# A change to a kernel

A Trainium2 kernel in Tile. Each change is traced through the code before it is run; then its result is given, and at the end why.

## The inputs

From the reference program:

~~~python
D_MODEL = 1024
BATCH = 1
SEQ = 1024
DEPTH = 1
CONV_WIDTH = D_MODEL
CONV_K = 3
N_Q_HEADS = 16
N_KV_HEADS = 4
HEAD_DIM = 64
ATTN_WIDTH = N_Q_HEADS * HEAD_DIM
KV_WIDTH = N_KV_HEADS * HEAD_DIM
WINDOW = 128
BLOCK = 128
N_BRANCHES = 2
EPS = 1e-6
NEG_INF = -1e30
IN_SIZES = (CONV_WIDTH, CONV_WIDTH, CONV_WIDTH, CONV_WIDTH,
            ATTN_WIDTH, KV_WIDTH, KV_WIDTH, ATTN_WIDTH,
            N_BRANCHES * D_MODEL)
IN_COLS = sum(IN_SIZES)
SPLIT_POINTS = tuple(int(c) for c in np.cumsum(IN_SIZES)[:-1])
N_MEM = 256
MIX_WIDTH = D_MODEL
POOL_WIDTH = MIX_WIDTH // 2
POOL_GROUPS = 4
POOL_GROUP_DIM = POOL_WIDTH // POOL_GROUPS
POOL_WINDOWS = (2, 4, 8, 16)
GLA_VALUE_WIDTH = MIX_WIDTH - POOL_WIDTH
GLA_KEY_WIDTH = GLA_VALUE_WIDTH // 2
GLA_HEADS = 4
GLA_DK = GLA_KEY_WIDTH // GLA_HEADS
GLA_DV = GLA_VALUE_WIDTH // GLA_HEADS
GLA_GATE_RANK = 16
GLA_GATE_NORMALIZER = 16.0
GLA_CHUNK = 64
OFF_Q = POOL_WIDTH
OFF_K = OFF_Q + GLA_KEY_WIDTH
XATTN_HEADS = 4
def setup_inputs(seed=0):
    out = dict(first_inputs(seed))
    for name, value in second_inputs(seed + 1).items():
        if name != "x":
            out[name + "_2"] = value
    return out
def setup_inputs(seed=0):
    import zlib
    import numpy as np
    out = dict(_drawn_inputs(seed))
    spreads = {}
    factors = {'q_norm_g': 8.0,
     'k_norm_g': 8.0,
     'sinks': 25.643,
     'gate_b': 8.0,
     'gk_b_2': 3.309,
     'gla_norm_w_2': 3.01,
     'norm_xattn_w_2': 8.0,
     'norm_mem_w_2': 7.201,
     'ffn_conv_b_2': 46.766,
     'norm_ffn_w_2': 8.0}
    for name, (base, spread) in spreads.items():
        noise = np.random.default_rng([zlib.crc32(name.encode()), seed]).standard_normal(out[name].shape)
        drawn = base * np.exp(spread * noise) if base else spread * noise
        out[name] = __import__('jax').numpy.asarray(drawn.astype(out[name].dtype))
    for name, factor in factors.items():
        out[name] = (out[name] * factor).astype(out[name].dtype)
    return out
~~~

## The kernel

This version passes the check below. Parts that the changes do not touch are left out, as marked.

~~~python
import numpy as np
from contextlib import ExitStack
import concourse.bass as bass
import concourse.tile as tile
from concourse import mybir
F32 = mybir.dt.float32
F32R = mybir.dt.float32r
U8 = mybir.dt.uint8
AF = mybir.ActivationFunctionType
ALU = mybir.AluOpType
AX = mybir.AxisListType
P = 128
D = 1024
NT = 1024
HT = 512
KT = 8
EPS = 1e-6
DFF = 2816
NFF = DFF // P
FF_GROUPS = ((0, 7), (7, 14), (14, 18), (18, 22))
POOL_WINDOWS = (2, 4, 8, 16)
VEC = {}
def _vec_layout():
    n = 0
    for name, w in (
        ("norm_g", 8), ("gate_b", 16), ("conv_w", 24), ("q_norm_g", 1), ("k_norm_g", 1),
        ("norm_mix", 8), ("pool_scale", 4), ("gk_b", 2), ("gla_norm", 1),
        ("norm_x", 8), ("norm_mem", 8), ("norm_ffn", 8),
        ("ffn_w", 132), ("ffn_b", 44), ("norm_fin", 8), ("sinks", 16),
    ):
        VEC[name] = n
        n += w
    VEC["_n"] = n
_vec_layout()
def _page_names():
# ... lines 36 to 45 left out
    names += [("wo", m) for m in range(KT)]
    names += [("glow",)]
    for p in range(2):
        names += [("q2", p), ("k2", p), ("v2", p, 0), ("v2", p, 1)]
    names += [("r2", i) for i in range(4)]
    names += [("p2", i) for i in range(4)]
# ... lines 52 to 61 left out
PAGES = _page_names()
PAGE = {n: i for i, n in enumerate(PAGES)}
def _stream():
    st = [("v", 0), ("v", 1)]
# ... lines 66 to 74 left out
    st += [("wo", m) for m in range(KT)] * 2
    st += [("glow",), ("p2", 0)]
    for p in range(2):
        st += [("q2", p), ("k2", p), ("v2", p, 0), ("v2", p, 1)]
    st += [("r2", 0), ("r2", 1), ("p2", 1), ("p2", 2), ("r2", 2), ("p2", 3), ("r2", 3)]
    st += [("wo2", m) for m in range(KT)] * 2
# ... lines 81 to 84 left out
    for g, (a, b) in enumerate(FF_GROUPS):
        for f in range(a, b):
            st += [("fg", f), ("fv", f)]
            if f == a and g in (1, 2):
                st += [("fd", g - 1, m) for m in range(KT)]
    st += [("fd", 2, m) for m in range(KT)]
    st += [("fd", 3, m) for m in range(KT)]
    return st
PAGE_COLS = {"glow": 128}
def build(tc, wp, vec, xT, memT, gk2, pw, cst, out, dbg=None):
    nc = tc.nc
    es = ExitStack()
    with es:
        _body(es, tc, nc, wp, vec, xT, memT, gk2, pw, cst, out, dbg)
def _body(es, tc, nc, wp, vec, xT, memT, gk2, pw, cst, out, dbg):
    cpool = es.enter_context(tc.tile_pool(name="cpool", bufs=1))
    wpool = es.enter_context(tc.tile_pool(name="wpool", bufs=2))
    hpool = es.enter_context(tc.tile_pool(name="hpool", bufs=64))
    gpool = es.enter_context(tc.tile_pool(name="gpool", bufs=8))
    tpool = es.enter_context(tc.tile_pool(name="tpool", bufs=8))
    spool = es.enter_context(tc.tile_pool(name="spool", bufs=4))
    psum = es.enter_context(tc.tile_pool(name="psum", bufs=1, space=bass.MemoryType.PSUM))
    es.enter_context(tc.manual_schedule())
    V, S, G, T = nc.vector, nc.scalar, nc.gpsimd, nc.tensor
    cnt = [0]
    def nm(s):
        cnt[0] += 1
        return f"{s}_{cnt[0]}"
    def hp(s, dt=F32, shape=(P, HT)):
        return hpool.tile(list(shape), dt, name=nm(s), tag="hp")
    def tp(s, dt=F32, shape=(P, HT)):
        return tpool.tile(list(shape), dt, name=nm(s), tag="tp")
    def pg(s, dt=F32, shape=(P, NT)):
        return gpool.tile(list(shape), dt, name=nm(s), tag="pg")
    def sm(s, shape, bufs=4):
        return spool.tile(list(shape), F32, name=nm(s), tag=s, bufs=bufs)
    def ps(tag, shape=(P, HT)):
        return psum.tile(list(shape), F32, name=nm("ps" + tag), tag=tag,
                         bufs={"mm": 3, "s": 2, "t": 2, "o": 1}[tag])
    def f(ap):
        return ap.bitcast(F32)
    def dump(name, ap):
        if dbg is not None and name in dbg:
            nc.sync.dma_start(dbg[name], ap)
    side = []
    def tick():
        W.flush()
        for g in list(side):
            if next(g, StopIteration) is StopIteration:
                side.remove(g)
    def drain():
        while side:
            tick()
    ident = cpool.tile([P, P], F32, name="ident")
    blk2 = cpool.tile([P, 2, 32], F32, name="blk2")
    mC = cpool.tile([P, P], F32, name="mC")
    ones = mC[:, 64:128]
    iC = cpool.tile([P, 2, P], U8, name="iC")
    rcnt = cpool.tile([P, 4, 16], F32, name="rcnt")
    vt = cpool.tile([P, VEC["_n"]], F32, name="vt")
    gkw = cpool.tile([16, 256], F32, name="gkw")
    nsink = cpool.tile([P, 16], F32, name="nsink")
    mhalf = cpool.tile([P, 8], F32, name="mhalf")
    def col(name, i=0, n=1):
        c = VEC[name] + i
        return vt[:, c:c + n]
    class Page:
        def __init__(self, his, los):
            self.his, self.los, self.n = his, los, 1024 // len(his)
        def __call__(self, c, n):
            i, c = c // self.n, c % self.n
            return self.his[i][:, c:c + n], self.los[i][:, c:c + n]
    class Weights:
        def __init__(self):
            self.names = _stream()
            self.raw, self.cut = {}, {}
            self.late = []
            self.nd = self.ns = self.ng = 0
        def dma(self):
            if self.nd < len(self.names):
                name = self.names[self.nd]
                n = ncols(name)
                raw = wpool.tile([P, 1024], F32, name=nm("wr"), tag="wr")
                nc.sync.dma_start(raw[:, :n], wp[PAGE[name], :, :n])
                self.raw[self.nd] = raw
                self.nd += 1
        def pf(self, spare=False):
            if self.ns < len(self.names):
                if self.ns >= self.nd:
                    self.dma()
                n = ncols(self.names[self.ns])
                raw = self.raw.pop(self.ns)
                if spare:
                    his = [hp("wsh", F32R) for _ in range(n // HT)]
                    los = [hp("wsl", F32R) for _ in range(n // HT)]
                    for i in range(n // HT):
                        c = slice(i * HT, (i + 1) * HT)
                        S.copy(his[i], raw[:, c])
                        self.late.append((los[i], raw[:, c], his[i]))
                else:
                    hi = wpool.tile([P, 1024], F32R, name=nm("wh"), tag="wh")
                    S.copy(hi[:, :n], raw[:, :n])
                    lo = wpool.tile([P, 1024], F32R, name=nm("wl"), tag="wl")
                    self.late.append((lo[:, :n], raw[:, :n], hi[:, :n]))
                    his, los = [hi], [lo]
                self.cut[self.ns] = Page(his, los)
                self.ns += 1
                while self.nd < min(self.ns + 2, len(self.names)):
                    self.dma()
        def flush(self):
            for lo, raw, hi in self.late:
                V.tensor_tensor(lo, raw, f(hi), ALU.subtract)
            self.late = []
        def get(self, name, pf=True, deep=False):
            assert self.names[self.ng] == name, (self.names[self.ng], name)
            if self.ns == self.ng:
                self.pf()
            self.flush()
            while pf and self.ns <= self.ng + (2 if deep else 1):
                self.pf(spare=deep and self.ns % 2 == 1)
            w = self.cut.pop(self.ng)
            self.ng += 1
            return w
    W = Weights()
    def ncols(name):
        if name[0] == "fd":
            a, b = FF_GROUPS[name[1]]
            return (b - a) * P
        return PAGE_COLS.get(name[0], 1024)
    def split(src, s, lo_in=None, eng=V):
        hi, lo = hp(s + "h", F32R), (lo_in or hp)(s + "l", F32R)
        S.copy(hi, src)
        eng.tensor_tensor(lo, src, f(hi), ALU.subtract)
        return hi, lo
    def mm3(out_ap, lh, ll, rh, rl, first, last):
        T.matmul(out_ap, lh, rh, start=first, stop=False)
        T.matmul(out_ap, lh, rl, start=False, stop=False)
        T.matmul(out_ap, ll, rh, start=False, stop=last)
    def dense(w, act, h, n=HT, msz=P, mid=None):
        o = ps("mm", (P, n))
        k = len(act)
        for kt in range(k):
            ah, al = act[kt][h]
            mm3(o[:msz], *w(kt * msz, msz), ah, al, kt == 0, kt == k - 1)
            if kt == k // 2 - 1:
                tick()
                if mid is not None:
                    mid()
        return o
    def both(name, act, evac):
        w = W.get(name)
        for h in range(2):
            evac(dense(w, act, h), h)
            tick()
    def first_two(na, nb, act, ea, eb):
        a = W.get(na)
        ea(dense(a, act, 0), 0)
        tick()
        b = W.get(nb, pf=False)
        eb(dense(b, act, 0), 0)
        tick()
# ... lines 246 to 251 left out
    def tokmajor(w, act, width, evac, halves=(0, 1)):
        for h in halves:
            for t2 in range(2):
                os_ = [ps("mm", (P, width)) for _ in range(2)]
                for half in range(2):
                    for i in range(2):
                        tk = slice((t2 * 2 + i) * P, (t2 * 2 + i + 1) * P)
                        for k in range(4):
                            kt = half * 4 + k
                            ah, al = act[kt][h]
                            mm3(os_[i], ah[:, tk], al[:, tk], *w[half](k * width, width), kt == 0, kt == KT - 1)
                        if half == 1:
                            evac(os_[i], h, t2 * 2 + i)
                    tick()
                    if half == 0 and t2 == 1 and h == 1:
                        W.pf()
    class Norm:
        def __init__(self):
            self.acc = None
        def add(self, x, eng=V):
            sq = tp("sq")[:, :x.shape[-1]]
            S.activation(sq, x, AF.Square)
            if self.acc is None:
                self.acc = sq
            else:
                eng.tensor_tensor(self.acc, self.acc, sq, ALU.add)
    def rstd_cols(sqs, nt, width, tag="t"):
        st = ps(tag, (P, 4, 64))
        for i, sq in enumerate(sqs):
            for t in range(nt):
                T.matmul(st[:, t, :], sq[:, t * P:(t + 1) * P], ones, start=i + t == 0, stop=i == len(sqs) - 1,
                         skip_group_check=True)
        ms = sm("ms", (P, 8))
        V.tensor_scalar(ms[:, :nt], st[:, :nt, 63], 1.0 / width, EPS, ALU.mult, ALU.add)
        rs = sm("rs", (P, 8))
        G.tensor_tensor(rs[:, :nt], ms[:, :nt], mhalf[:, :nt], ALU.pow)
        return rs
    def bcast_cols(rs, nt, tag="t"):
        R = ps(tag)
        for t in range(nt):
            T.matmul(R[:, t * P:(t + 1) * P], rs[:, t:t + 1].to_broadcast([P, P]), ident, start=True, stop=True)
        return R
    class Splits:
        def __init__(self, pool=False):
            self.due, self.n, self.pool = None, 0, pool
        def add(self, src, dst, s, lo_in=None):
            hi, lo = hp(s + "h", F32R), (lo_in or hp)(s + "l", F32R)
            S.copy(hi, src)
            dst[0], dst[1] = hi, lo
            self.flush()
            self.due = (lo, src, hi)
        def flush(self):
            if self.due is not None:
                lo, src, hi = self.due
                eng = G if self.pool and self.n % 2 else V
                eng.tensor_tensor(lo, src, f(hi), ALU.subtract)
                self.n += 1
                self.due = None
    def norm_thread(sqs, src, gname, h, nxt, fast, wait=1):
# ... lines 311 to 316 left out
        R = bcast_cols(rs, 4)
        sp = Splits(pool=fast)
        for kt in range(KT):
# ... lines 320 to 329 left out
    def grid(n):
        return [[None, None] for _ in range(n)]
    xs = grid(KT)
    def load_x(h, kt, eng=nc.sync):
        xs[kt][h] = hp("x")
        eng.dma_start(xs[kt][h], xT[kt, :, h * HT:(h + 1) * HT])
# ... lines 336 to 347 left out
    for kt in range(KT):
        load_x(1, kt)
    nc.gpsimd.dma_start(mC, cst[:, 128:256])
    nc.gpsimd.dma_start(ident, cst[:, 0:128])
    G.memset(mhalf, -0.5)
    G.memset(blk2, 0.0)
# ... lines 354 to 358 left out
    def raw_split(kt, h):
        x, g = xs[kt][h], col("norm_g", kt)
        hi, lo = hp("xrh", F32R), hp("xrl", F32R)
        S.activation(hi, x, AF.Copy, scale=g)
        V.scalar_tensor_tensor(lo, x, g, f(hi), ALU.mult, ALU.subtract)
        nrms[h].add(x, V if h and kt % 2 else G)
        hR[kt][h] = (hi, lo)
    def k_split(i):
        for p in range(2):
            wk[p].append(split(wkr[p, i], "wk"))
    def x_thread(h):
        rx[h] = rstd_cols([nrms[h].acc], 4, D, "o")
        for _ in range(3):
            yield
        R = bcast_cols(rx[h], 4, "s")
        yield
        sp = Splits(pool=True)
        for kt in range(KT):
            t = tp("xn")
            V.scalar_tensor_tensor(t, xs[kt][h], col("norm_g", kt), R, ALU.mult, ALU.mult)
            hT[kt][h] = [None, None]
            sp.add(t, hT[kt][h], "xn")
            if kt % 2:
                yield
        sp.flush()
    kp = [(pg("kh", F32R), pg("kl", F32R)) for _ in range(2)]
    wk = [[], []]
    def k_mm(o, p, kt, h):
        wh, wl = wk[p][kt // 4]
        c = slice(kt % 4 * P, kt % 4 * P + P)
        mm3(o, wh[:, c], wl[:, c], *hR[kt][h], kt == 0, kt == KT - 1)
    def k_dense(h):
        os_ = [ps("mm") for _ in range(2)]
        if h == 0:
            for kt in range(KT):
                for p in range(2):
                    k_mm(os_[p], p, kt, h)
            for p in range(2):
                k_evac(os_[p], p, h)
        else:
            for p in range(2):
                for kt in range(KT):
                    k_mm(os_[p], p, kt, h)
                    if kt == 3:
                        tick()
                k_evac(os_[p], p, h)
                tick()
    def k_evac(o, p, h):
        kh, kl = kp[p]
        sq = tp("ksq")
        S.activation(sq, o, AF.Square)
        kg = tp("kg")
        V.tensor_scalar(kg, o, col("k_norm_g"), None, ALU.mult)
        def thread():
            yield
            if p:
                yield
            st = ps("t", (P, 4, 64))
            for t in range(4):
                T.matmul(st[:, t, :], sq[:, t * P:(t + 1) * P], blk2.rearrange("p a b -> p (a b)"), start=True, stop=True)
            yield
            ms, r2 = sm("ms", (P, 8)), sm("r2", (P, 4))
            V.scalar_tensor_tensor(r2, rx[h][:, :4], 1.0 / 64, rx[h][:, :4], ALU.mult, ALU.mult)
            V.tensor_tensor(ms.rearrange("p (a b) -> p a b", b=2), st[:, :, 0:64:32],
                            r2[:, :, None].to_broadcast([P, 4, 2]), ALU.mult)
            V.tensor_scalar(ms, ms, EPS, None, ALU.add)
            rs = sm("rs", (P, 8))
            G.tensor_tensor(rs, ms, mhalf, ALU.pow)
            G.tensor_tensor(rs.rearrange("p (a b) -> p a b", b=2), rs.rearrange("p (a b) -> p a b", b=2),
                            rx[h][:, :4, None].to_broadcast([P, 4, 2]), ALU.mult)
            yield
            rb = tp("rb")
            V.tensor_copy(rb.rearrange("p (a b) -> p a b", b=64), rs[:, :, None].to_broadcast([P, 8, 64]))
            yield
            yield
            R = ps("t")
            for t in range(4):
                T.matmul(R[:, t * P:(t + 1) * P], rb[:, t * P:(t + 1) * P], ident, start=True, stop=True)
            yield
            V.tensor_tensor(kg, kg, R, ALU.mult)
            sl = slice(h * HT, (h + 1) * HT)
            S.copy(kh[:, sl], kg)
            V.tensor_tensor(kl[:, sl], kg, f(kh[:, sl]), ALU.subtract)
        side.insert(0, thread())
    vv = [(pg("vh", F32R, (P, 4, 256)), pg("vl", F32R, (P, 4, 256))) for _ in range(2)]
    def v_evac(o, h, t):
        vh, vl = vv[h]
        r = rx[h][:, t:t + 1]
        S.activation(vh[:, t, :], o, AF.Copy, scale=r)
        V.scalar_tensor_tensor(vl[:, t, :], o, r, f(vh[:, t, :]), ALU.mult, ALU.subtract)
    def second_half():
        for kt in range(KT):
            raw_split(kt, 1)
            if kt % 2:
                yield
        yield
        yield
        yield from x_thread(1)
    k_split(0)
    for kt in range(4):
        raw_split(kt, 0)
    k_split(1)
    for kt in range(4, KT):
        raw_split(kt, 0)
    wv = [W.get(("v", 0)), W.get(("v", 1), pf=False)]
    nc.gpsimd.dma_start(rcnt, cst[:, 386:450].rearrange("p (a b) -> p a b", a=4))
    iCf = tp("iCf", shape=(P, 2, P))
    nc.gpsimd.dma_start(iCf, cst[:, 450:706].rearrange("p (a b) -> p a b", a=2))
    nc.gpsimd.dma_start(gkw, gk2)
    k_dense(0)
    side.append(second_half())
    side.append(x_thread(0))
    tokmajor(wv, hR, 256, v_evac, (0,))
    k_dense(1)
    V.tensor_copy(iC, iCf)
    V.tensor_scalar(nsink, col("sinks", 0, 16), -1.0, None, ALU.mult)
    tokmajor(wv, hR, 256, v_evac, (1,))
    oT = [[[None, None] for _ in range(4)] for _ in range(2)]
    def z_evac(p, j):
        def run(o, h):
            t = hp("o")
            S.activation(t, o, AF.Silu)
            oT[p][j][h] = t
        return run
    for p in range(2):
        for j in range(4):
            if (p, j) == (0, 0):
                first_two(("z", 0, 0), ("z", 0, 1), hT, z_evac(0, 0), z_evac(0, 1))
            elif (p, j) != (0, 1):
                both(("z", p, j), hT, z_evac(p, j))
    qT = {}
    rqt = {}
    def q_group(p, h):
        rq = spool.tile([P, 4, 4, 2], F32, name=nm("rq"), tag="rq", bufs=3)
        rqt[p, h] = rq
        for j in range(4):
            w = W.get(("q", p, j), pf=False)
            o = dense(w, hT, h, mid=W.pf)
            tick()
            sq = tp("qsq")
            S.activation(sq, o, AF.Square)
            qh, ql = hp("qh", F32R), hp("ql", F32R)
            S.activation(qh, o, AF.Copy, scale=col("q_norm_g"))
            V.scalar_tensor_tensor(ql, o, col("q_norm_g"), f(qh), ALU.mult, ALU.subtract)
            qT[p, j, h] = (qh, ql)
            def stats(sq=sq, j=j):
                st = ps("t", (P, 4, 64))
                for t in range(4):
                    T.matmul(st[:, t, :], sq[:, t * P:(t + 1) * P], blk2.rearrange("p a b -> p (a b)"), start=True, stop=True)
                ms = sm("ms", (P, 8))
                V.tensor_scalar(ms.rearrange("p (a b) -> p a b", b=2), st[:, :, 0:64:32], 1.0, 64 * EPS, ALU.mult, ALU.add)
                G.tensor_tensor(rq[:, :, j, :], ms.rearrange("p (a b) -> p a b", b=2),
                                mhalf.rearrange("p (a b) -> p a b", b=2), ALU.pow)
                return
                yield
            side.append(stats())
    class Unit:
        def __init__(self, p, h, b, par):
            self.p, self.h, self.b, self.par = p, h, b, par
            self.n = 4 * h + b
            self.rows = slice(par * 64, par * 64 + 64)
            self.qc = slice(b * P, (b + 1) * P)
        def scores(self):
            p, n, h, par = self.p, self.n, self.h, self.par
            kh, kl = kp[p]
            rows, qc = self.rows, self.qc
            pr = tp("pr", shape=(P, 4, P))
            c0 = 0 if n else P
            kc = slice((n - 1) * P + c0, (n + 1) * P)
            if n == 0:
                G.memset(pr, -1e30)
            for half in range(2):
                s = ps("s", (P, 2, 256))
                for jj in range(2):
                    qh, ql = qT[p, half * 2 + jj, h]
                    mm3(s[:, jj, c0:], qh[rows, qc], ql[rows, qc], kh[rows, kc], kl[rows, kc], True, True)
                hs = slice(2 * half, 2 * half + 2)
                if n:
                    S.copy(pr[:, hs, :], s[:, :, 0:P])
                V.copy_predicated(pr[:, hs, :], iC[:, 0:1, :].to_broadcast([P, 2, P]), s[:, :, P:])
            rq = rqt[p, h]
            g = 2 * p + par
            mx = sm("mx", (P, 4))
            V.tensor_reduce(mx, pr, axis=AX.X, op=ALU.max, negate=True)
            V.tensor_tensor(mx, mx, rq[:, self.b, :, par], ALU.mult)
            nmx = sm("nmx", (P, 4))
            V.tensor_tensor(nmx, mx, nsink[:, g * 4:g * 4 + 4], ALU.min)
            sd = sm("sd", (P, 4))
            V.tensor_tensor(sd, nmx, col("sinks", g * 4, 4), ALU.add)
            self.pr, self.nmx, self.sd = pr, nmx, sd
        def expo(self):
            S.activation(self.sd, self.sd, AF.Exp)
            den = sm("den", (P, 4))
            rq = rqt[self.p, self.h]
            for j in range(4):
                S.activation(self.pr[:, j, :], self.pr[:, j, :], AF.Exp, bias=self.nmx[:, j:j + 1],
                             scale=rq[:, self.b, j, self.par:self.par + 1], accum_out=den[:, j:j + 1])
            self.den = den
        def finish(self):
            pr, den = self.pr, self.den
            V.tensor_tensor(den, den, self.sd, ALU.add)
            V.reciprocal(den, den)
            V.tensor_tensor(pr, pr, den[:, :, None].to_broadcast([P, 4, P]), ALU.mult)
        def turn(self):
            pt = ps("t", (P, 4, P))
            for j in range(4):
                T.transpose(pt[:, j, :], self.pr[:, j, :], ident)
            ch, cl = tp("pch", F32R, (P, 4, P)), tp("pcl", F32R, (P, 4, P))
            S.copy(ch, pt)
            V.tensor_tensor(cl, pt, f(ch), ALU.subtract)
            ops = []
            p, n = self.p, self.n
            vc = slice(p * P, (p + 1) * P)
            if n:
                ph, pl = tp("pph", F32R, (P, 4, P)), tp("ppl", F32R, (P, 4, P))
# ... lines 574 to 585 left out
        def values(self):
            o = ps("o")
            k = len(self.ops)
            for i, (a0, a1, b0, b1) in enumerate(self.ops):
                mm3(o, a0, a1, b0.rearrange("p a b -> p (a b)"), b1.rearrange("p a b -> p (a b)"), i == 0, i == k - 1)
            for j in range(4):
                t = oT[self.p][j][self.h]
                V.tensor_tensor(t[self.rows, self.qc], t[self.rows, self.qc], o[self.rows, j * P:(j + 1) * P], ALU.mult)
    osp = grid(KT)
    def attention():
# ... lines 596 to 599 left out
        for i in range(n + 3):
# ... lines 601 to 608 left out
            if i < n:
                units[i].scores()
            if i >= n - 6 and todo:
                j, h = todo.pop(0)
                osp[j][h] = split(oT[0][j][h], "o")
# ... lines 614 to 627 left out
    def gb_evac(m, fn):
        t = pg("mg")
        mg.append(t)
        def run(o, h):
            S.activation(t[:, h * HT:(h + 1) * HT], o, fn, bias=col("gate_b", 8 + m))
        return run
    for m in range(4):
# ... lines 635 to 638 left out
    def ao_evac(m):
        def run(o, h):
            sl = slice(h * HT, (h + 1) * HT)
            V.tensor_tensor(mg[m][:, sl], mg[m][:, sl], o, ALU.mult)
        return run
# ... lines 644 to 650 left out
    for c in range(KT):
        cs, accs, prev = [], [], []
        w0, w1, w2 = (col("conv_w", k * 8 + c) for k in range(3))
        def cc_evac(o, h):
            t = tp("cc")
            S.copy(t, o)
            cs.append(t)
        def cv_evac(o, h):
            cv = tp("cvp", shape=(P, HT + 2))
            if h == 0:
                G.memset(cv[:, 0:2], 0.0)
# ... lines 662 to 670 left out
        def cz_evac(o, h):
            t = tp("csz")
            S.activation(t, o, AF.Silu)
            V.tensor_tensor(accs[h], accs[h], t, ALU.mult)
        def cb_evac(o, h):
            V.tensor_tensor(accs[h], accs[h], o, ALU.mult)
            yc[c][h] = split(accs[h], "yc")
# ... lines 678 to 683 left out
    def mg_split(m, h):
        mgs[m][h] = split(mg[m][:, h * HT:(h + 1) * HT], "mg")
    def mg_thread(h, n):
        for m in range(n):
            mg_split(m, h)
            if m % 2:
                yield
    for m in range(KT):
        sg = []
        def ga_evac(o, h):
            t = tp("ga")
            S.activation(t, o, AF.Sigmoid, bias=col("gate_b", m))
            sg.append(t)
        def co_evac(o, h):
            sl = slice(h * HT, (h + 1) * HT)
            V.tensor_tensor(sg[h], sg[h], o, ALU.mult)
            V.tensor_tensor(mg[m][:, sl], mg[m][:, sl], sg[h], ALU.add)
            if m == KT - 1 and h == 0:
                mg_split(m, h)
        both(("ga", m), hT, ga_evac)
        if m == KT - 1:
            side.append(mg_thread(0, m))
            for h in range(2):
                for kt in range(KT):
                    load_x(h, kt, nc.gpsimd)
        both(("co", m), yc, co_evac)
    side.append(mg_thread(1, KT))
    dump("mg", mg[0])
    def residual(wname, act, gname, nxt, fast=True):
        for h in range(2):
            nrm = Norm()
            for m in range(KT):
                w = W.get((wname, m))
                o = dense(w, act, h)
                V.tensor_tensor(xs[m][h], xs[m][h], o, ALU.add)
                nrm.add(xs[m][h], V if m == KT - 1 else G)
                tick()
            side.append(norm_thread([nrm.acc], xs, gname, h, nxt, fast and h == 1, 1 + (h and not fast)))
    xn = grid(KT)
    residual("wo", mgs, "norm_mix", xn)
    gl = [None, None]
    def glow_evac(o, h):
        t = hp("gl")
        S.copy(t[:16], o[:16])
        gl[h] = t
    pwc = [None]
    cat = grid(KT)
    def p_evac(i):
        win = POOL_WINDOWS[i]
        ph_, pl_ = pg("poh", F32R), pg("pol", F32R)
        hist = []
        c = slice(i * P, (i + 1) * P)
        pr_ = sm("pwr", (P, P), 1)
        nc.gpsimd.dma_start(pr_, pw[:, c])
        ph = spool.tile([P, P], F32R, name=nm("pwh"), tag="pwh", bufs=1)
        S.copy(ph, pr_)
        pl = spool.tile([P, P], F32R, name=nm("pwl"), tag="pwl", bufs=1)
        V.tensor_tensor(pl, pr_, f(ph), ALU.subtract)
        def run(o, h):
            pt = tp("pt", shape=(P, HT + 16))
            if h == 0:
                G.memset(pt[:, 0:16], 0.0)
            else:
                V.tensor_copy(pt[:, 0:16], hist[0][:, HT:HT + 16])
            S.copy(pt[:, 16:], o)
            hist.append(pt)
            src, d = pt, 1
            while d < win:
                nx = tp("pw", shape=(P, HT + 16))
                V.tensor_tensor(nx[:, 2 * d - 1:], src[:, 2 * d - 1:], src[:, d - 1:HT + 16 - d], ALU.add)
                src, d = nx, 2 * d
            s = tp("pd")
            V.scalar_tensor_tensor(s, src[:, 16:], 1.0 / win, pt[:, 16:], ALU.mult, ALU.subtract)
            if h == 0:
                t16 = sm("t16", (P, 16), 1)
                V.tensor_tensor(t16[:, :win], src[:, 16:16 + win], rcnt[:, i, :win], ALU.mult)
                V.tensor_tensor(s[:, :win], t16[:, :win], pt[:, 16:16 + win], ALU.subtract)
            hi, lo = tp("pdh", F32R), tp("pdl", F32R)
            S.copy(hi, s)
            V.tensor_tensor(lo, s, f(hi), ALU.subtract)
            def mix():
                for _ in range(3):
                    yield
                o = ps("t")
                mm3(o, ph, pl, hi, lo, True, True)
                sl = slice(h * HT, (h + 1) * HT)
                S.activation(ph_[:, sl], o, AF.Copy, scale=col("pool_scale", i))
                V.scalar_tensor_tensor(pl_[:, sl], o, col("pool_scale", i), f(ph_[:, sl]), ALU.mult, ALU.subtract)
                cat[i][h] = (ph_[:, sl], pl_[:, sl])
            side.append(mix())
        return run
    def glow_dense(a, h):
        o = ps("mm")
        for kt in range(KT):
            ah, al = xn[kt][h]
            mm3(o[:16], *a(kt * 16, 16), ah, al, kt == 0, kt == KT - 1)
            if kt == 3:
                tick()
        return o
    gates = {}
    def gate_chain(p, h, wait=1):
        for _ in range(wait):
            yield
        z = ps("t")
        T.matmul(z, gkw[:, p * P:(p + 1) * P], gl[h][:16], start=True, stop=True)
        a, b = tp("ga"), tp("gb")
        S.activation(a, z, AF.Abs, bias=col("gk_b", p))
        V.tensor_scalar(b, z, col("gk_b", p), 0.0, ALU.add, ALU.min)
        yield
        S.activation(a, a, AF.Exp, scale=-1.0)
        S.activation(a, a, AF.Ln, bias=1.0)
        yield
        V.tensor_tensor(b, b, a, ALU.subtract)
        for c in range(8):
            cs_ = slice(c * 64, (c + 1) * 64)
            V.tensor_tensor_scan(a[:, cs_], b[:, cs_], b[:, cs_], 0.0, ALU.add, ALU.bypass)
        e1, e2, e3 = hp("e1"), hp("e2"), hp("e3")
        g3 = a.rearrange("p (c t) -> p c t", t=64)
        V.tensor_tensor(e3.rearrange("p (c t) -> p c t", t=64), g3[:, :, 63:64].to_broadcast([P, 8, 64]), g3,
                        ALU.subtract)
        yield
        S.activation(e1, a, AF.Exp, scale=1.0 / 16)
        S.activation(e2, a, AF.Exp, scale=-1.0 / 16)
        dc = sm("dc", (P, 8), 4)
        S.activation(dc, g3[:, :, 63], AF.Exp, scale=1.0 / 16)
        S.activation(e3, e3, AF.Exp, scale=1.0 / 16)
        gates[p, h] = (e1, e2, e3, dc)
    a = W.get(("glow",))
    glow_evac(glow_dense(a, 0), 0)
    side.append(gate_chain(0, 0))
    tick()
    b = W.get(("p2", 0), pf=False)
    pe = p_evac(0)
    pe(dense(b, xn, 0), 0)
    tick()
    o = glow_dense(a, 1)
    W.pf()
    glow_evac(o, 1)
    side.append(gate_chain(0, 1, 2))
    tick()
    pe(dense(b, xn, 1), 1)
    tick()
    v2 = {}
    gla = grid(4)
    def gla_project(p, first=False):
        def q_evac(o, h):
            e1 = gates[p, h][0]
            V.scalar_tensor_tensor(e1, o, 0.125, e1, ALU.mult, ALU.mult)
        def k_evac2(o, h):
            e2, e3 = gates[p, h][1:3]
            V.tensor_tensor(e3, o, e3, ALU.mult)
            V.tensor_tensor(e2, o, e2, ALU.mult)
            def turn():
                yield
                tt = ps("t", (P, 4, P))
                for t in range(4):
                    T.transpose(tt[:, t, :], e3[:, t * P:(t + 1) * P], ident)
                S.copy(e3.rearrange("p (a b) -> p a b", a=4), tt)
            side.append(turn())
        both(("q2", p), xn, q_evac)
        both(("k2", p), xn, k_evac2)
        if first:
            side.append(gate_chain(1, 0))
            side.append(gate_chain(1, 1, 2))
        v2[p] = [pg("v2", shape=(P, 4, 256)) for _ in range(2)]
        def v_evac2(o, h, t):
            S.copy(v2[p][h][:, t, :], o)
        tokmajor([W.get(("v2", p, 0)), W.get(("v2", p, 1), pf=False)], xn, 256, v_evac2)
    def gla_thread(p):
        st = [pg("st", shape=(P, 8, P)) for _ in range(2)]
        G.memset(st[0][:, 0, :], 0.0)
        for c in range(15):
            h, t, r0 = c // 8, (c % 8) // 2, (c % 2) * 64
            o = ps("s", (P, 256))
            T.matmul(o, gates[p, h][2][r0:r0 + 64, t * P:(t + 1) * P], v2[p][h][r0:r0 + 64, t, :], start=True, stop=True)
            h1, c1 = (c + 1) // 8, (c + 1) % 8
            dc = gates[p, h][3]
            for a in range(2):
                rw = slice(a * 64, a * 64 + 64)
                V.scalar_tensor_tensor(st[h1][rw, c1, :], st[h][rw, c % 8, :], dc[rw, c % 8:c % 8 + 1],
                                       o[rw, a * P:(a + 1) * P], ALU.mult, ALU.add)
            if c % 2:
                yield
        def unit(h, a):
            rw = slice(a * 64, a * 64 + 64)
            qd, kd = gates[p, h][:2]
            s = ps("t", (P, 4, P))
            for t in range(4):
                tk = slice(t * P, (t + 1) * P)
                T.matmul(s[:, t, :], kd[rw, tk], qd[rw, tk], start=True, stop=True)
            sc = tp("sc", shape=(P, 4, P))
            G.memset(sc, 0.0)
            V.copy_predicated(sc, iC[:, 1:2, :].to_broadcast([P, 4, P]), s)
            yield
            o = ps("o")
            for t in range(4):
                T.matmul(o[:, t * P:(t + 1) * P], v2[p][h][:, t, a * P:(a + 1) * P], sc[:, t, :], start=True, stop=False,
                         skip_group_check=True)
                for cc in range(2):
                    c = 2 * t + cc
                    if h == 0 and c == 0:
                        continue
                    T.matmul(o[:, c * 64:(c + 1) * 64], st[h][rw, c, :], qd[rw, c * 64:(c + 1) * 64],
                             start=False, stop=cc == 1, skip_group_check=True)
            sq = tp("osq")
            S.activation(sq, o, AF.Square)
            og = hp("og")
            V.tensor_scalar(og, o, col("gla_norm"), None, ALU.mult)
            yield
            rs = rstd_cols([sq], 4, P)
            yield
            yield
            R = bcast_cols(rs, 4)
            V.tensor_tensor(og, og, R, ALU.mult)
            gla[2 * p + a][h] = og
        live = []
        for h in range(2):
            for a in range(2):
                live.append(unit(h, a))
                for g in list(live):
                    if next(g, StopIteration) is StopIteration:
                        live.remove(g)
                yield
        while live:
            for g in list(live):
                if next(g, StopIteration) is StopIteration:
                    live.remove(g)
            yield
    def r_evac(i):
        def run(o, h):
            t = tp("sr")
            S.activation(t, o, AF.Silu)
            V.tensor_tensor(gla[i][h], gla[i][h], t, ALU.mult)
            cat[4 + i][h] = split(gla[i][h], "gla", tp if i == 3 else None)
        return run
    gla_project(0, True)
    side.append(gla_thread(0))
    gla_project(1)
    drain()
    side.append(gla_thread(1))
    both(("r2", 0), xn, r_evac(0))
    both(("r2", 1), xn, r_evac(1))
    both(("p2", 1), xn, p_evac(1))
    drain()
    both(("p2", 2), xn, p_evac(2))
    both(("r2", 2), xn, r_evac(2))
    both(("p2", 3), xn, p_evac(3))
    both(("r2", 3), xn, r_evac(3))
    drain()
    dump("gla", gla[0][0])
    order = [4, 5, 6, 7, 0, 1, 2, 3]
    act = [cat[i] for i in order]
    mem = []
    def mem_thread():
        ml = []
        for i in range(4):
            t = tp("mem", shape=(P, 2, 256))
            nc.gpsimd.dma_start(t, memT[2 * i:2 * i + 2].rearrange("k p t -> p k t"))
            ml.append(t)
        yield
        yield
        st = ps("t", (P, 4, 64))
        for i in range(4):
            sq = tp("msq", shape=(P, 2, 256))
            S.activation(sq, ml[i], AF.Square)
            yield
            for k in range(2):
                for t in range(2):
                    T.matmul(st[:, t, :], sq[:, k, t * P:(t + 1) * P], ones, start=i + k + t == 0, stop=i == 3 and k == 1,
                             skip_group_check=True)
        ms = sm("ms", (P, 8))
        V.tensor_scalar(ms[:, :2], st[:, :2, 63], 1.0 / D, EPS, ALU.mult, ALU.add)
# ... lines 956 to 958 left out
        R = bcast_cols(rs, 2)
        for i in range(4):
            for k in range(2):
                V.scalar_tensor_tensor(ml[i][:, k, :], ml[i][:, k, :], col("norm_mem", 2 * i + k), R[:, :256],
                                       ALU.mult, ALU.mult)
            hi, lo = split(ml[i].rearrange("p a b -> p (a b)"), "mem")
            for k in range(2):
                c = slice(k * 256, (k + 1) * 256)
                mem.append([(hi[:, c], lo[:, c])])
            yield
    xn = grid(KT)
    side.append(mem_thread())
    residual("wo2", act, "norm_x", xn, False)
    km = []
    kmt = [(pg("kmh", F32R, (P, 4, 256)), pg("kml", F32R, (P, 4, 256))) for _ in range(2)]
    for m in range(KT):
        w = W.get(("mk", m), deep=True)
        o = dense(w, mem, 0, 256)
        kh, kl = kmt[m // 4]
        S.copy(kh[:, m % 4, :], o)
        V.tensor_tensor(kl[:, m % 4, :], o, f(kh[:, m % 4, :]), ALU.subtract)
        km.append((kh[:, m % 4, :], kl[:, m % 4, :]))
        tick()
    vm = [(pg("vmh", F32R), pg("vml", F32R)) for _ in range(2)]
    for c in range(2):
        os_ = [ps("s" if c else "mm") for _ in range(2)]
        for i in range(4):
            w = W.get(("mv", c, i), deep=4 * c + i < 6)
            for k in range(2):
                kt = 2 * i + k
                ah, al = mem[kt][0]
                for t in range(2):
                    tk = slice(t * P, (t + 1) * P)
                    mm3(os_[t], ah[:, tk], al[:, tk], *w(k * HT, HT), kt == 0, kt == KT - 1)
            tick()
        for t in range(2):
            sl = slice(c * HT, (c + 1) * HT)
            S.copy(vm[t][0][:, sl], os_[t])
            V.tensor_tensor(vm[t][1][:, sl], os_[t], f(vm[t][0][:, sl]), ALU.subtract)
    drain()
    ox = grid(KT)
    def xattn(h, q):
        def soft(hd, t2):
            s = ps("s", (P, 2, 256))
            for tt in range(2):
                tk = slice((2 * t2 + tt) * P, (2 * t2 + tt + 1) * P)
                for k in range(2):
                    qh, ql = q[2 * hd + k]
                    kh, kl = km[2 * hd + k]
                    mm3(s[:, tt, :], qh[:, tk], ql[:, tk], kh, kl, k == 0, k == 1)
            mx = sm("mx", (P, 4))
            V.tensor_reduce(mx[:, :2], s, axis=AX.X, op=ALU.max)
            nmx = sm("nmx", (P, 4))
            V.tensor_scalar(nmx[:, :2], mx[:, :2], -1.0 / 16, None, ALU.mult)
            pr = tp("xp", shape=(P, 2, 256))
            den = sm("den", (P, 4))
            for tt in range(2):
# ... lines 1016 to 1018 left out
        def norm(pr, den):
            V.reciprocal(den[:, :2], den[:, :2])
            V.tensor_tensor(pr, pr, den[:, :2, None].to_broadcast([P, 2, 256]), ALU.mult)
        def turn(pr, t2, pth, ptl):
            pt = ps("t", (P, 2, 2, P))
            for tt in range(2):
                for mt in range(2):
                    T.transpose(pt[:, mt, tt, :], pr[:, tt, mt * P:(mt + 1) * P], ident)
            for mt in range(2):
                c = slice(t2 * 256, (t2 + 1) * 256)
                src = pt[:, mt].rearrange("p a b -> p (a b)")
                S.copy(pth[mt][:, c], src)
                V.tensor_tensor(ptl[mt][:, c], src, f(pth[mt][:, c]), ALU.subtract)
        def values(hd, pth, ptl):
            for k in range(2):
                o = ps("s" if k else "o")
                dc = slice((2 * hd + k) * P, (2 * hd + k + 1) * P)
                for mt in range(2):
                    mm3(o, vm[mt][0][:, dc], vm[mt][1][:, dc], pth[mt], ptl[mt], mt == 0, mt == 1)
                oh, ol = hp("oxh", F32R), hp("oxl", F32R)
                S.copy(oh, o)
                V.tensor_tensor(ol, o, f(oh), ALU.subtract)
                ox[2 * hd + k][h] = (oh, ol)
# ... lines 1042 to 1055 left out
    def xq(h):
        q = []
        for m in range(KT):
            w = W.get(("xq", m))
            o = dense(w, xn, h)
            qh, ql = hp("xqh", F32R), hp("xql", F32R)
            S.copy(qh, o)
            V.tensor_tensor(ql, o, f(qh), ALU.subtract)
            q.append((qh, ql))
            tick()
        return q
# ... lines 1067 to 1105 left out
    def down(g, halves, norms=None):
        act = [acts[ft][1:] for ft in range(*FF_GROUPS[g])]
        for m in range(KT):
            w = W.get(("fd", g, m))
            for h in halves:
                o = dense(w, act, h)
                V.tensor_tensor(xs[m][h], xs[m][h], o, ALU.add)
                if norms is not None:
                    norms.add(xs[m][h])
                tick()
# ... lines 1116 to 1125 left out
    def final(sqs, h, c, n, last):
# ... lines 1127 to 1133 left out
        R = bcast_cols(rs, n // P)
# ... lines 1135 to 1165 left out
def _layout(inp):
    A = lambda n: np.ascontiguousarray(np.asarray(inp[n]))
    w = {}
    def tiles(W, n):
        K = W.shape[0]
        return W[:, n * P:(n + 1) * P].reshape(K // P, P, P).transpose(1, 0, 2).reshape(P, -1)
    w_in = A("w_in")[0]
    c0 = 0
# ... lines 1174 to 1190 left out
    def put(name, a):
        pages[PAGE[name], :, :a.shape[1]] = a
    def rows(W, k0, nk):
        return W[k0 * P:(k0 + nk) * P].reshape(nk, P, -1).transpose(1, 0, 2).reshape(P, -1)
# ... lines 1195 to 1242 left out
    def cols(a):
        return np.asarray(a).reshape(-1, P).T
    vec = np.concatenate([
        cols(A("norm_g")), cols(A("gate_b")), cols(A("conv_w")),
        np.tile(A("q_norm_g")[0], 2)[:, None], np.tile(A("k_norm_g")[0], 2)[:, None],
# ... lines 1248 to 1270 left out
def kernel(**inputs):
# ... lines 1272 to 1277 left out
    for name, a in _layout(inputs).items():
        arrays[f"in_{name}_dram"] = a
        args.append(nc.dram_tensor(f"in_{name}_dram", a.shape, _mybir.dt.from_np(a.dtype), kind="ExternalInput").ap())
    args.append(nc.dram_tensor("out_0_dram", (KT, P, NT), F32, kind="ExternalOutput").ap())
# ... lines 1282 to 1287 left out
~~~

## The check

Each version is built for the chip and then run in the instruction-level simulator with its race detector on. The run must end, and the outputs must be finite and agree with the reference within bounds. A version can fail by a data race, a semaphore race, a deadlock, NaN or inf, wrong values, a read of memory that it has not written, or a refusal by the build. The simulator fills memory that was never written with NaN and refuses most reads of bytes that still belong to an earlier tile. Tile gives a tile its slot at its first write; tiles of one tag take their slots in the order in which the code first writes them, while other ready work may be reordered; a deadlock over slots is found when the kernel is built.

## Change 1, to the kernel above

~~~diff
--- before.py
+++ after.py
@@ -142,7 +142,7 @@
     iC = cpool.tile([P, 2, P], U8, name="iC")
     rcnt = cpool.tile([P, 4, 16], F32, name="rcnt")
     vt = cpool.tile([P, VEC["_n"]], F32, name="vt")
-    gkw = cpool.tile([16, 256], F32, name="gkw")
+    gkw = cpool.tile([32, 256], F32, name="gkw")
     nsink = cpool.tile([P, 16], F32, name="nsink")
     mhalf = cpool.tile([P, 8], F32, name="mhalf")
     def col(name, i=0, n=1):
@@ -464,7 +464,8 @@
     nc.gpsimd.dma_start(rcnt, cst[:, 386:450].rearrange("p (a b) -> p a b", a=4))
     iCf = tp("iCf", shape=(P, 2, P))
     nc.gpsimd.dma_start(iCf, cst[:, 450:706].rearrange("p (a b) -> p a b", a=2))
-    nc.gpsimd.dma_start(gkw, gk2)
+    for i in range(2):
+        nc.gpsimd.dma_start(gkw[16 * i:16 * i + 16], gk2)
     k_dense(0)
     side.append(second_half())
     side.append(x_thread(0))
@@ -724,7 +725,7 @@
     gl = [None, None]
     def glow_evac(o, h):
         t = hp("gl")
-        S.copy(t[:16], o[:16])
+        S.copy(t[:32], o[:32])
         gl[h] = t
     pwc = [None]
     cat = grid(KT)
@@ -772,11 +773,20 @@
                 cat[i][h] = (ph_[:, sl], pl_[:, sl])
             side.append(mix())
         return run
-    def glow_dense(a, h):
+    gw = [None]
+    def glow_weights():
+        w = W.get(("glow",))
+        t = tp("gw", F32R, (P, KT, 32))
+        hi, lo = (x.rearrange("p (k c) -> p k c", c=16) for x in w(0, KT * 16))
+        S.copy(t[:, :, 0:16], f(hi))
+        V.tensor_copy(t[:, :, 16:32], f(lo))
+        gw[0] = t
+    def glow_dense(h):
         o = ps("mm")
         for kt in range(KT):
             ah, al = xn[kt][h]
-            mm3(o[:16], *a(kt * 16, 16), ah, al, kt == 0, kt == KT - 1)
+            T.matmul(o[:32], gw[0][:, kt, :], ah, start=kt == 0, stop=False, skip_group_check=True)
+            T.matmul(o[:16], gw[0][:, kt, 0:16], al, start=False, stop=kt == KT - 1, skip_group_check=True)
             if kt == 3:
                 tick()
         return o
@@ -785,7 +795,7 @@
         for _ in range(wait):
             yield
         z = ps("t")
-        T.matmul(z, gkw[:, p * P:(p + 1) * P], gl[h][:16], start=True, stop=True)
+        T.matmul(z, gkw[:, p * P:(p + 1) * P], gl[h][:32], start=True, stop=True)
         a, b = tp("ga"), tp("gb")
         S.activation(a, z, AF.Abs, bias=col("gk_b", p))
         V.tensor_scalar(b, z, col("gk_b", p), 0.0, ALU.add, ALU.min)
@@ -808,15 +818,15 @@
         S.activation(dc, g3[:, :, 63], AF.Exp, scale=1.0 / 16)
         S.activation(e3, e3, AF.Exp, scale=1.0 / 16)
         gates[p, h] = (e1, e2, e3, dc)
-    a = W.get(("glow",))
-    glow_evac(glow_dense(a, 0), 0)
+    glow_weights()
+    glow_evac(glow_dense(0), 0)
     side.append(gate_chain(0, 0))
     tick()
     b = W.get(("p2", 0), pf=False)
     pe = p_evac(0)
     pe(dense(b, xn, 0), 0)
     tick()
-    o = glow_dense(a, 1)
+    o = glow_dense(1)
     W.pf()
     glow_evac(o, 1)
     side.append(gate_chain(0, 1, 2))
@@ -864,38 +874,51 @@
                                        o[rw, a * P:(a + 1) * P], ALU.mult, ALU.add)
             if c % 2:
                 yield
-        def unit(h, a):
-            rw = slice(a * 64, a * 64 + 64)
+        def unit(h, b):
             qd, kd = gates[p, h][:2]
-            s = ps("t", (P, 4, P))
-            for t in range(4):
-                tk = slice(t * P, (t + 1) * P)
-                T.matmul(s[:, t, :], kd[rw, tk], qd[rw, tk], start=True, stop=True)
-            sc = tp("sc", shape=(P, 4, P))
+            c0 = 4 * b
+            qz = tp("qz", shape=(P, 4, 2, 64))
+            G.memset(qz, 0.0)
+            for a in range(2):
+                rw = slice(a * 64, a * 64 + 64)
+                G.tensor_copy(qz[rw, :, a, :], qd[rw, b * 256:(b + 1) * 256].rearrange("p (c t) -> p c t", t=64))
+            s = ps("t", (P, 4, 2, 64))
+            for c in range(4):
+                T.matmul(s[:, c].rearrange("p a t -> p (a t)"), kd[:, (2 * b + c // 2) * P:(2 * b + c // 2 + 1) * P],
+                         qz[:, c].rearrange("p a t -> p (a t)"), start=True, stop=True)
+            sc = tp("sc", shape=(P, 4, 2, 64))
             G.memset(sc, 0.0)
-            V.copy_predicated(sc, iC[:, 1:2, :].to_broadcast([P, 4, P]), s)
-            yield
-            o = ps("o")
-            for t in range(4):
-                T.matmul(o[:, t * P:(t + 1) * P], v2[p][h][:, t, a * P:(a + 1) * P], sc[:, t, :], start=True, stop=False,
-                         skip_group_check=True)
+            for t in range(2):
+                V.copy_predicated(sc[:, 2 * t:2 * t + 2],
+                                  iC[:, 1, :].rearrange("p (c a t) -> p c a t", c=2, a=1).to_broadcast([P, 2, 2, 64]),
+                                  s[:, 2 * t:2 * t + 2])
+            yield
+            o = ps("o", (P, 2, 256))
+            for t in range(2):
+                for a in range(2):
+                    T.matmul(o[:, a, t * P:(t + 1) * P], v2[p][h][:, 2 * b + t, a * P:(a + 1) * P], sc[:, 2 * t:2 * t + 2, a, :],
+                             start=a == 0, stop=False, skip_group_check=True)
                 for cc in range(2):
                     c = 2 * t + cc
-                    if h == 0 and c == 0:
+                    if h == 0 and c0 + c == 0:
                         continue
-                    T.matmul(o[:, c * 64:(c + 1) * 64], st[h][rw, c, :], qd[rw, c * 64:(c + 1) * 64],
+                    T.matmul(o[:, :, c * 64:(c + 1) * 64], st[h][:, c0 + c, :], qz[:, c].rearrange("p a t -> p (a t)"),
                              start=False, stop=cc == 1, skip_group_check=True)
             sq = tp("osq")
-            S.activation(sq, o, AF.Square)
-            og = hp("og")
-            V.tensor_scalar(og, o, col("gla_norm"), None, ALU.mult)
+            S.activation(sq, o.rearrange("p a t -> p (a t)"), AF.Square)
+            og = []
+            for a in range(2):
+                if b == 0:
+                    gla[2 * p + a][h] = hp("gla")
+                og.append(gla[2 * p + a][h][:, b * 256:(b + 1) * 256])
+                V.tensor_scalar(og[a], o[:, a], col("gla_norm"), None, ALU.mult)
             yield
             rs = rstd_cols([sq], 4, P)
             yield
             yield
             R = bcast_cols(rs, 4)
-            V.tensor_tensor(og, og, R, ALU.mult)
-            gla[2 * p + a][h] = og
+            for a in range(2):
+                V.tensor_tensor(og[a], og[a], R[:, a * 256:(a + 1) * 256], ALU.mult)
         live = []
         for h in range(2):
             for a in range(2):
~~~

### Trace

1. The hunks, in order.
- `gkw` grows from [16, 256] to [32, 256] in `cpool`.
- `gk2` is loaded twice, into `gkw[0:16]` and `gkw[16:32]`, on the GpSimd queue.
- `glow_evac` copies 32 partitions of the "mm" PSUM tile into an "hp" tile.
- New `glow_weights` builds a "tp" tile [128, 8, 32] F32R from the hi and lo page. `glow_dense` issues two matmuls per kt instead of three.
- The gate matmul contracts over 32 partitions.
- The call sites use `glow_weights()` and `glow_dense(h)`.
- `unit(h, b)` now covers both heads and 256 tokens: new "tp" tile `qz`, PSUM `s` ("t") and `o` ("o") reshaped, new start flags, `gla` tiles ("hp") written in two halves.

2. Gate weights. Do the two DMAs overlap? Partitions 0-15 and 16-31 are disjoint, source and destination are both [16, 256] F32, and a DMA may address any partition. The growth costs no bytes per partition. Both halves are written before `gate_chain` reads `gkw[:, p*P:(p+1)*P]`.

3. `glow_weights`. `ncols(("glow",))` is 128, and `w(0, KT*16)` returns columns 0:128 of hi and lo, seen as [128, 8, 16]. `W.get` calls `flush()` before the page is returned, so `lo` has its writer traced before `V.tensor_copy(t[:, :, 16:32], f(lo))`. All 32 columns of each kt are written. Both writers output F32R, so the matmul operand comes from F32R writes. The tile takes 8·32·4 = 1024 bytes, inside the 2112-byte "tp" slot.

4. `glow_dense`. At kt=0 the first matmul has `start=True` and writes partitions 0-31, which is quadrant 0 of the bank. Rows 0-15 receive Whi·ah and rows 16-31 receive Wlo·ah. The second adds Whi·al onto rows 0-15, whose bits are set. For kt=1 to 7 all matmuls accumulate. The gate matmul with `gkw` doubled sums rows i and 16+i against the same weight row, giving gk2ᵀ(hh + hl + lh), the earlier product. `S.copy(t[:32], o[:32])` writes every row that `gl[h][:32]` reads.

5. Does `gw` hold a "tp" slot too long? It lives from `glow_weights` to `glow_dense(1)`. Between them `p_evac(0).run` with win=2 takes pt, one pw, pd, pdh, pdl, and `gate_chain(0, 0)` takes ga and gb. That gives gw + 5 + 2 = 8 of 8 at most, and pw is free after its last reader inside `run`. A `norm_thread` "xn" tile may also be taken there; its lines are partly left out. Such tiles release on their own readers. The readers of gw in `glow_dense(1)` need `xn[kt][1]`, whose temporaries need only two rotating slots. No cycle follows from the printed lines.

6. `qz` and scores. `G.memset(qz, 0.0)` covers the tile. Then `qz[rw, :, a, :]` gets head a's queries on head a's 64 key rows only, starting at partition 0 or 64, SBUF to SBUF, legal on GpSimd. For c=0..3, `kd` columns (2b + c//2)·128 give token tile 2b or 2b+1; at b=1, c=3 that is 384:512, in bounds. Contraction over all 128 rows meets zeros on the other head, so s[key, c, a, q] is head a's score. Each matmul is a closed group with `start=True` on 128 disjoint columns; clearing bits leaves earlier data readable.

7. Mask. The old mask `iC[:, 1, :]` is [key, 128 queries]. The new view splits queries into (c=2, t=64) and broadcasts over a, matching `sc[:, 2t:2t+2]` as [c, a, t]. Both t are covered, and `sc` is zeroed first. The pattern has three free dims and one PSUM input, so the indices hold.

8. The `o` accumulation. `o` is [128, 2, 256] fp32 = 2048 bytes, one bank. Head 0 owns columns 0:256, head 1 columns 256:512. The Trainium skill, "PSUM — Partial Sum Buffer", states that a first matmul clears the written-bits of the whole bank on the quadrants it writes, and that a matmul without the flag adds where the bit is set and overwrites where it is clear. MATMULs complete in program order. Run for h=0, b=1:
- t=0, a=0: `start=True`, all bits cleared, columns 0:128 written and set.
- t=0, a=1: `start=False`, columns 256:384 have clear bits, so they are overwritten and set.
- c=0: columns 0:64 and 256:320, bits set, state term added. c=1: 64:128 and 320:384, added.
- t=1, a=0: `start=True` again, all bits cleared, data of t=0 kept, columns 128:256 written.
- t=1, a=1: columns 384:512, clear, overwritten.
- c=2: 128:192 and 384:448, added. c=3: 192:256 and 448:512, added.
The suspicion was that the second start damages an open group. Every t=0 matmul is issued before it, and no later matmul touches t=0 columns. The other suspicion, stale data under a=1, is closed by `start=a == 0` clearing the bank just before.

9. State term. `st[h][:, c0+c, :]` is read on all 128 partitions. Slot (0, 0) is zeroed by memset and skipped here anyway. The scan writes `st[h1][rw, c1, :]` for both a, for c+1 = 1..15, so st[0][1..7] and st[1][0..7] are fully written. Largest index c0+c = 7. With `qz[:, c]` zero off its own head, out[dv, a, q] takes only head a's state rows. The output is a strided [128, 2, 64] pattern against a flat 128-column moving operand, in the same (a, t) order. The counts agree and the skill states that a strided output sets bits only on the columns it addresses. Whether the builder wants matching dims is not settled by the printed lines; the passing code feeds `T.transpose` and `mm3` plain two-dimensional slices only.

10. Norm. `sq` columns are (a, 256 tokens). `rstd_cols([sq], 4, P)` gives block t' = 2a + token tile, and `bcast_cols` returns R in the same order, so `R[:, a*256:(a+1)*256]` fits `og[a]`. `gla[2p+a][h]` is created at b=0 in a unit's second segment. The driver advances unit (h, 0) one step ahead of (h, 1), so the tile exists when b=1 slices 256:512. Both halves are written and scaled.

11. Are `gla` reads still traced after the last scaling? `r_evac(0)` at h=0 for p=0 follows `drain()`. For p=1, `r_evac(2)` follows the `drain()` after ("p2", 1). `r_evac(0)` and `r_evac(1)` read p=0 tiles only. Closed by those two drains.

12. Pool pressure in `gla_thread`. Each unit now holds qz and sc across one yield, then sq for one more. In steady state that is qz, sc and two sq at most, one more "tp" tile than before. For p=1 it runs beside `r_evac` (one sr) and `p_evac(1)`. The scan takes 7 ticks, units run from tick 8, which is the last tick of ("r2", 1). `p_evac(1).run` at h=0 holds pt, two pw, pd, pdh, pdl, with pw and pd released within `run`. Live across ticks are pt, pdh, pdl plus qz, sc, sq: six, leaving two for the pw chain. At h=1, after tick 11: pt0, pdh0, pdl0 (mix waits three ticks, runs at tick 13), qz, sc of the last unit, sq of unit 2, which is read at tick 12, and sq of unit 1 already read at tick 10 or 11. Recount: units start at ticks 8, 9, 10, 11, and `run` h=1 follows tick 11 (ticks 9 mid, 10 after h=0, 11 mid). Held: pt0, pdh0, pdl0, qz3, sc3, sq2 = 6. pt1 makes 7 and frees pt0, giving 6. pw makes 7, the second pw 8, the first frees to 7, pd 8, the second pw frees to 7, pdh 8, and pdl needs a ninth while pd is live. pt1 is free by then: its last traced reader is the pd instruction, since `hist[1]` is never read. So the count is pdh0, pdl0, qz3, sc3, sq2, pd, pdh1, pdl1 = 8. It fits exactly. The "hp" count peaks as before, four `gla` tiles per p.

13. Weighing. No fault follows from the printed lines. The riskiest new access is the `start=False` write to `o[:, 1, ...]`, closed by `start=a == 0` in the same t. The remaining risks are the "tp" pool at exactly 8 of 8 and a builder check on the strided matmul output. The version is forecast to pass.

Verdict before the run: it passes the check (chance of passing: 66 in 100).

### Result

The version passed the check.

## Why change 1 passed

A near version failed with a data race:

~~~text
PsumBankConflict: PSUM bank conflict (core 0): PE WRITE(pst_1581_9561) and the earlier PE WRITE(pst_1581_9561) both use PSUM bank 5, partitions 0-31, and nothing orders them: the earlier instruction is PE instruction #5835 and engine PE is only synchronized with PE instructions through #5815. PSUM collision: two Tensor Engine matmuls from different row tiles (stationary operands at SBUF partitions 0 and 64, tiling mode 64x128) write the same PSUM bank quadrant (partitions 0-127 and 0-127) without ordering. The PE array runs different row tiles of one tiling mode concurrently; on trn2 this is NRT error 1004 (PSUM_COLLISION) at 4 or more fp32 columns per matmul and silently wrong sums at 1-2 c [cut]
~~~

From that version to this one:

~~~diff
--- before.py
+++ after.py
@@ -883,19 +883,19 @@
                 rw = slice(a * 64, a * 64 + 64)
                 G.tensor_copy(qz[rw, :, a, :], qd[rw, b * 256:(b + 1) * 256].rearrange("p (c t) -> p c t", t=64))
-            s = ps("t", (P, 2, 2, P))
-            for a in range(2):
-                rw = slice(a * 64, a * 64 + 64)
-                for t in range(2):
-                    tk = slice((2 * b + t) * P, (2 * b + t + 1) * P)
-                    T.matmul(s[:, a, t, :], kd[rw, tk], qd[rw, tk], start=True, stop=True)
-            sc = tp("sc", shape=(P, 2, 2, P))
+            s = ps("t", (P, 4, 2, 64))
+            for c in range(4):
+                T.matmul(s[:, c].rearrange("p a t -> p (a t)"), kd[:, (2 * b + c // 2) * P:(2 * b + c // 2 + 1) * P],
+                         qz[:, c].rearrange("p a t -> p (a t)"), start=True, stop=True)
+            sc = tp("sc", shape=(P, 4, 2, 64))
             G.memset(sc, 0.0)
-            V.copy_predicated(sc.rearrange("p a b c -> p (a b) c"), iC[:, 1:2, :].to_broadcast([P, 4, P]),
-                              s.rearrange("p a b c -> p (a b) c"))
+            for t in range(2):
+                V.copy_predicated(sc[:, 2 * t:2 * t + 2],
+                                  iC[:, 1, :].rearrange("p (c a t) -> p c a t", c=2, a=1).to_broadcast([P, 2, 2, 64]),
+                                  s[:, 2 * t:2 * t + 2])
             yield
             o = ps("o", (P, 2, 256))
             for t in range(2):
                 for a in range(2):
-                    T.matmul(o[:, a, t * P:(t + 1) * P], v2[p][h][:, 2 * b + t, a * P:(a + 1) * P], sc[:, a, t, :],
+                    T.matmul(o[:, a, t * P:(t + 1) * P], v2[p][h][:, 2 * b + t, a * P:(a + 1) * P], sc[:, 2 * t:2 * t + 2, a, :],
                              start=a == 0, stop=False, skip_group_check=True)
                 for cc in range(2):
~~~

The weak point is the score tile `s = ps("t", ...)`, one 2048-byte bank that now holds both heads. The deciding rule is in the Trainium skill, "PSUM — Partial Sum Buffer", and the message agrees with it: matmuls from different row tiles of one tiling mode must not write one bank quadrant unordered.

The near version issued `T.matmul(s[:, a, t, :], kd[rw, tk], qd[rw, tk], ...)`, with `rw` starting at partition 0 for a=0 and 64 for a=1. These are the message's "stationary operands at SBUF partitions 0 and 64, tiling mode 64x128", both writing pst_1581_9561 in bank 5. The pair is likely an a=0 matmul (#5835) and a following a=1 matmul. Disjoint columns did not help.

This version reads `kd[:, ...]` on all 128 partitions against `qz[:, c]`. `G.memset(qz, 0.0)` and the per-head `G.tensor_copy(qz[rw, :, a, :], ...)` keep the heads apart by zeros, so all four matmuls use one row tile. The state matmul into `o` does the same with `st[h][:, c0 + c, :]`.

The original kernel also sliced `kd[rw, tk]`, but `unit(h, a)` fixed one `rw` per unit and took its own `s`, so one tile never received two 64-row tiles. On the chip: not run.

The trace in hindsight. The forecast was right, but the trace missed the main risk. Step 6 noted "Contraction over all 128 rows" only for values and never asked about row tiles sharing the bank of `s`. Step 8 closed the `o` flags, relying on program order, which suffices here because every matmul there spans 128 rows and so none comes from a different row tile. Step 12 recounts to units starting at ticks 8 to 11 and 8 of 8 "tp" slots. Step 5 rested partly on left-out `norm_thread` lines, and step 9 left the builder's view of the strided output open. The result settles, for the build and simulator, the strided output, the unexamined strided operand `sc[:, 2 * t:2 * t + 2, a, :]` and the slot count.

To carry over. When a change merges two heads into one PSUM tile, list the start partition and row count of the stationary operand of every matmul that writes that bank. Slices at partitions 0 and 64 of one tiling mode that write one bank quadrant collide, when nothing orders them, even on disjoint columns, while full 128-row operands against zero-filled data stay in one row tile.
